# A change to a kernel

A Trainium2 kernel in raw Bass. Each change is traced through the code before it is run; then its result is given, and at the end why.

## The inputs

From the reference program:

~~~python
D_MODEL = 1024
BATCH = 1
SEQ = 512
DEPTH = 2
GRID_W = 64
Q_BLOCK = 128
RET_CHUNK = 128
NORM_EPS = 1e-6
DIFF_HEADS = 4
DIFF_HEAD_DIM = 64
DIFF_V_DIM = 2 * DIFF_HEAD_DIM
DIFF_WIDTH = DIFF_HEADS * DIFF_V_DIM
PARTIAL_ROT_DIM = DIFF_HEAD_DIM // 4
PARTIAL_ROPE_THETA = 500000.0
RET_HEADS = 4
RET_KEY_DIM = 128
RET_VAL_DIM = 128
RET_WIDTH = RET_HEADS * RET_VAL_DIM
RET_ROPE_THETA = 10000.0
GQA_Q_HEADS = 8
GQA_KV_HEADS = 2
GQA_GROUP = GQA_Q_HEADS // GQA_KV_HEADS
GQA_HEAD_DIM = 64
GQA_WIDTH = GQA_Q_HEADS * GQA_HEAD_DIM
AXIAL_DIM = GQA_HEAD_DIM // 2
AXIAL_ROPE_THETA = 10000.0
N_BRANCHES = 3
BRANCH_WIDTH = 512
D_FF = 4 * D_MODEL
IN_COLS = 7424
CTX_LEN = 256
D_MIX = D_MODEL
F_GROUPS = 4
F_GROUP_DIM = 64
F_WIDTH = F_GROUPS * F_GROUP_DIM
MLA_HEADS = 8
QK_NOPE_DIM = 64
QK_ROPE_DIM = 32
V_HEAD_DIM = 64
MLA_WIDTH = MLA_HEADS * V_HEAD_DIM
Q_LORA_RANK = 256
KV_LORA_RANK = 128
CONV_WIDTH = D_MIX - F_WIDTH - MLA_WIDTH
CONV_KERNEL = 31
N_MOD = 6
EPS = 1e-6
def setup_inputs(seed=0):
    out = dict(first_inputs(seed))
    for name, value in second_inputs(seed + 1).items():
        if name != "x":
            out[name + "_2"] = value
    return out
def setup_inputs(seed=0):
    import zlib
    import numpy as np
    out = dict(_drawn_inputs(seed))
    spreads = {}
    factors = {'diff_q_norm': 5.298,
     'diff_k_norm': 5.998,
     'diff_subln': 5.267,
     'ret_group_norm': 7.385,
     'gqa_q_norm': 8.0,
     'gqa_k_norm': 8.0,
     'ctx_2': 8.0,
     'c_ctx_2': 3.646,
     'b_mod_2': 5.203,
     'norm1_g_2': 8.0,
     'q_norm_g_2': 8.0,
     'w_uq_2': 3.764,
     'kv_norm_g_2': 8.0,
     'b_dw_2': 33.455,
     'conv_ln_g_2': 8.0,
     'conv_ln_b_2': 39.998,
     'norm2_g_2': 3.433}
    for name, (base, spread) in spreads.items():
        noise = np.random.default_rng([zlib.crc32(name.encode()), seed]).standard_normal(out[name].shape)
        drawn = base * np.exp(spread * noise) if base else spread * noise
        out[name] = __import__('jax').numpy.asarray(drawn.astype(out[name].dtype))
    for name, factor in factors.items():
        out[name] = (out[name] * factor).astype(out[name].dtype)
    return out
~~~

## The kernel

This version passes the check below. Parts that the changes do not touch are left out, as marked.

~~~python
import math
from contextlib import ExitStack
import numpy as np
import concourse.bass as bass
from concourse import mybir
F32 = mybir.dt.float32
F32R = mybir.dt.float32r
ACT = mybir.ActivationFunctionType
ALU = mybir.AluOpType
AX = mybir.AxisListType
P = 128
SEQ = 512
CTX = 256
ALL = SEQ + CTX
D = 1024
KT = D // P
DEPTH = 2
GRID_W = 64
# ... lines 19 to 26 left out
QUARTERS = 4
RAW = 4
HI_AHEAD, LO_AHEAD = 3, 2
PARTS = 4
TOEPLITZ = SEQ + SEQ - P
ROW = {}
# ... lines 33 to 42 left out
class Seq:
    def __init__(self):
        self.n = 0
# ... lines 46 to 51 stand in the diff
                 layer=None, maps=None, n=None, norm=None, pair=None, part=None, qt=None, root=None, rope=None,
                 scale=None, score=None, slot=None, sq=None, t=None, table=None, tap=None, tile=None, tiles=None,
                 use=None, v=None, what=None):
        self.name, self.width = name, width
        self.aux, self.branch, self.chunk, self.column, self.columns, self.d = aux, branch, chunk, column, columns, d
        self.dst, self.gain, self.gate_reuse, self.h, self.hd, self.head = dst, gain, gate_reuse, h, hd, head
        self.index, self.jt, self.kind, self.last, self.layer, self.maps = index, jt, kind, last, layer, maps
        self.n, self.norm, self.pair, self.part, self.qt, self.root = n, norm, pair, part, qt, root
        self.rope, self.scale, self.score, self.slot, self.sq, self.t = rope, scale, score, slot, sq, t
        self.table, self.tap, self.tile, self.tiles, self.use, self.v = table, tap, tile, tiles, use, v
        self.what = what
# ... lines 63 to 67 left out
def head_schedule(layer, num):
    events, ends = [], []
    def put(at, name, **more):
        s = Step(name, **more)
        events.append((at, len(events), s))
        return s
    def project(use, columns, **more):
        n = len(ends)
        at, apart = (n, 2) if n < 2 else (PARTS * n, 1)
        whole = Step("project", use=use, columns=columns, layer=layer, **more)
        for i in range(PARTS - 1):
            put(at + apart * i, "part", index=i, head=whole)
        events.append((at + apart * (PARTS - 1), len(events), whole))
        ends.append(at + apart * (PARTS - 1) + 1)
        return ends[-1]
    def between_units(at, place):
# ... lines 84 to 90 stand in the diff
            at = end + 1.5
            put(at, "head_norm", rope=r)
# ... lines 93 to 100 stand in the diff
    def finish(at, att, kind, h):
        if kind == "ret":
            mean = put(at + 2, "ret_mean", head=att)
            put(at + 2.3, "ret_centred", head=mean)
            put(at + 2.6, "ret_square", head=att).mean = mean
        final = put(at + 3.6, "final", head=att)
# ... lines 107 to 111 left out
    for use in ("k", 0, "v", 1, 2, 3):
# ... lines 113 to 122 left out
        hd = num["head"]()
        diffs.append(hd)
        for dst, column, name in (("q", DIFF_Q, "diff_q_norm"), ("k", DIFF_K, "diff_k_norm")):
# ... lines 126 to 129 left out
        hd = num["head"]()
        rets.append(hd)
        for dst, column, scale in (("q", RET_Q, 1.0), ("k", RET_K, P ** -0.5)):
# ... lines 133 to 138 left out
        hd = diffs[part] if kind == "diff" else None
# ... lines 140 to 155 left out
        at = UNIT_START + UNIT_SPACE * unit + 1.05
        starts.append([at, at + 0.3, at + UNIT_SPACE, at + UNIT_SPACE + 0.3])
    for at in RET_SCORES:
        starts.append([at + 1.4 * t for t in range(4)])
    for h, places in enumerate(starts):
        at = places[0]
# ... lines 162 to 172 left out
    at = ends[-1]
# ... lines 174 to 180 left out
def number_steps(order, num, last):
    for s in order:
        name = s.name
        if name == "part" and s.index == 0:
# ... lines 185 to 191 stand in the diff
                s.earlier_turn, last["value_tile"] = last["value_turn"], s.tile
            if s.use == "swish":
                s.swish, s.earlier_tile = num["swish"](), last["swish_tile"]
                last["swish_tile"] = s.tile
        elif name == "head_norm":
            s.rope.sum_aux = num["aux"]()
        elif name == "head_root":
            s.rope.root = num["root"]()
# ... lines 200 to 208 stand in the diff
        elif name == "value_turn":
            s.turn, s.tile = num["turn"](), last["value_tile"]
            last["value_turn"] = s.turn
            s.free_after = -1 if s.hd is None else last.get(("attend", s.hd - 2), -1)
# ... lines 213 to 271 left out
            s.chunk, s.tile = num["chunk"](), num["tile"]()
# ... lines 273 to 288 left out
def mixer_schedule(last):
# ... lines 290 to 293 left out
    def chunk(use, column, slot=0):
# ... lines 295 to 297 left out
    def rotate(h):
# ... lines 299 to 427 left out
            mark["normed", s.what] = s.normed + s.tiles
        elif s.name == "rank_square":
            s.sq = s.norm.sq = num["sq"](s.norm.tiles)
# ... lines 431 to 438 left out
class Plan:
    def __init__(self):
        num = self.num = {k: Seq() for k in (
# ... lines 442 to 448 stand in the diff
            s = Step("layer", layer=layer)
            s.norm1 = self.norm(KT)
            s.heads = number_steps(head_schedule(layer, num), num, last)
            s.heads_split_end = num["split"].n
            s.out = self.linear(KT)
            s.norm2 = self.norm(KT)
            s.mlp = self.linear(2 * KT * QUARTERS)
            s.mlp.tile_m = num["mlp_tile"](KT * QUARTERS)
            self.layers.append(s)
        self.param_aux = num["aux"]()
        self.first_chunks, self.first_tiles = num["chunk"].n, num["tile"].n
# ... lines 460 to 470 left out
            s.mlp.tile_m = num["mlp_tile"](KT * QUARTERS)
            self.second.append(s)
        self.final = self.norm(KT, "mid", SEQ)
        for parts, after in ((self.layers, self.second[0].norm1), (self.second, self.final)):
# ... lines 475 to 479 left out
    def norm(self, tiles, bank="aux", width=SEQ):
        n = self.num
        return Step("norm", tiles=tiles, width=width, sq=n["sq"](tiles), aux=n[bank](), root=n["root"](), v=n["split"](tiles),
                    chunk=n["chunk"].n, tile=n["tile"].n, norm=n["norm"]())
# ... lines 484 to 486 left out
def constants():
    f = np.float32
    pos = np.arange(SEQ, dtype=f)
    def angles(p, dim, theta):
        inv = (f(theta) ** (-np.arange(0, dim, 2, dtype=f) / f(dim))).astype(f)
        return (p[:, None] * inv[None, :]).astype(f).astype(np.float64)
    def table(blocks):
        cos, sin = np.ones((P, SEQ)), np.zeros((P, SEQ))
        rot = np.zeros((P, P))
        for at, ang in blocks:
# ... lines 497 to 505 stand in the diff
    ret = angles(pos, P, 10000.0)
    row = angles(np.floor(pos / GRID_W), 32, 10000.0)
    col = angles(pos % GRID_W, 32, 10000.0)
    tables = [table([(0, partial), (64, partial)]), table([(0, ret)]),
# ... lines 510 to 516 stand in the diff
    ang = np.concatenate([np.floor(pos / GRID_W)[:, None] * inv, (pos % GRID_W)[:, None] * inv], axis=-1)
    ang = ang.astype(f).astype(np.float64)
    mcos, msin, mrot = np.ones((P, SEQ)), np.zeros((P, SEQ)), np.zeros((P, P))
    for half in range(2):
        mcos[64 + 16 * half:80 + 16 * half, :SEQ] = np.cos(ang).T
        msin[64 + 16 * half:80 + 16 * half, :SEQ] = (2 * half - 1) * np.sin(ang).T
# ... lines 523 to 531 left out
def build(nc, a, out):
    plan = Plan()
    ctx = ExitStack()
    with ctx:
        def sb(name, shape, dt=F32, scope=ctx):
            return scope.enter_context(nc.sbuf_tensor(name, shape, dt))
        def sem(name):
            return ctx.enter_context(nc.semaphore(name))
# ... lines 540 to 550 left out
        mod = sb("mod", [P, DEPTH, MOD_COLS, 2])
        silu = sb("silu", [P, KT, 2])
# ... lines 553 to 559 stand in the diff
        sb("place_of_b0", [P, 7 * SEQ], scope=turn)
        gw0 = sb("gw0", [P, 4, SEQ], scope=turn)
# ... lines 562 to 564 left out
        bhi = sb("bhi", [P, 12, SEQ], F32R, one_scope)
# ... lines 566 to 568 left out
        sq = sb("sq", [P, 2, SEQ], scope=one_scope)
        root = sb("root", [P, 2, SEQ], scope=one_scope)
        rawb = sb("rawb", [P, 2, SEQ], scope=one_scope)
        vst = rawb
        ropes = sb("ropes", [P, 6, SEQ], scope=one_scope)
        lag = sb("lag", [P, TOEPLITZ], scope=one_scope)
        halves_mask = sb("halves_mask", [P, 2], scope=one_scope)
        small = sb("small", [P, 16 + 8 + 4], scope=one_scope)
# ... lines 577 to 585 left out
        head_scope = ExitStack()
# ... lines 587 to 592 left out
        t1, t2 = turned[:, 0], turned[:, 1]
        dlag = turned[:, :, :].rearrange("p a b -> p (a b)")[:, 0:TOEPLITZ]
        probs = sb("probs", [P, 4, SEQ], scope=head_scope)
        fo = sb("fo", [P, SEQ], scope=head_scope)
        fsq = sb("fsq", [P, SEQ], scope=head_scope)
        gq = sb("gq", [P, 4, SEQ], scope=head_scope)
        gk = sb("gk", [P, SEQ], scope=head_scope)
# ... lines 600 to 605 stand in the diff
        glo = sb("glo", [P, KT, SEQ], F32R, merge_scope)
        sb("place_of_fsq", [P, SEQ], scope=merge_scope)
# ... lines 608 to 614 left out
        turn = ExitStack()
# ... lines 616 to 629 left out
        turn = ExitStack()
# ... lines 631 to 635 left out
        turn = ExitStack()
# ... lines 637 to 642 left out
        turn = ExitStack()
# ... lines 644 to 648 left out
        turn = ExitStack()
# ... lines 650 to 671 left out
        ps = ctx.enter_context(nc.psum_tensor("ps", [P, 8, 512], F32))
        AUX, SCORE, TURN, ATT = 2, 4, 6, 7
        TURNED, OUT = 4, 6
# ... lines 675 to 683 left out
        bank_evac = [sem(f"bank_evac{b}") for b in range(2)]
        aux_free = [sem(f"aux_free{b}") for b in range(2)]
# ... lines 686 to 691 stand in the diff
        fsq_ready, fsq_used, mean_done, gqa_hi = sem("fsq_ready"), sem("fsq_used"), sem("mean_done"), sem("gqa_hi")
        v_ready, hi_ready, lo_ready = sem("v_ready"), sem("hi_ready"), sem("lo_ready")
# ... lines 694 to 702 left out
        mod_made, mod_kept, mod_turned = sem("mod_made"), sem("mod_kept"), sem("mod_turned")
# ... lines 704 to 726 left out
        def bank_done(eng, sems, n):
            eng.wait_ge(sems[n % 2], n // 2 + 1)
# ... lines 729 to 745 left out
        def _(sp):
            for half in range(2):
                cols = slice(D // 2 * half, D // 2 * (half + 1))
                sp.dma_start(xrow[:, :, cols], a["x"][0][:, cols].rearrange("(t p) d -> p t d", p=P)).then_inc(x_in[half], 16)
            def rows(name, view, at=0, width=P):
                n = view.shape[0]
                sp.dma_start(prow[ROW[name]:ROW[name] + n, at:at + width], view).then_inc(param_in, 16)
# ... lines 753 to 766 left out
            for l in range(DEPTH):
                for i, name in enumerate(("ret_decay_fwd", "ret_decay_bwd")):
                    at = (2 * l + i) * RET_HEADS
                    sp.dma_start(drow[0:1, at:at + RET_HEADS], a[name][l:l + 1]).then_inc(param_in, 16)
                    n += 1
            assert n == PARAM_DMAS
            def slot(chunk):
                if chunk >= RAW:
                    sp.wait_ge(chunk_done, chunk - RAW + 1)
# ... lines 776 to 780 left out
            def second_constants():
                sp.dma_start(crow[:, :, :], a["ctx_2"][0].rearrange("(t p) d -> p t d", p=P)).then_inc(second_in, 16)
# ... lines 783 to 786 left out
                sp.dma_start(mats2[:, :, :], a["mats2"].rearrange("m p c -> p m c")).then_inc(second_in, 16)
                sp.dma_start(dft_features[:, :], a["dft_features"]).then_inc(second_in, 16)
            def static_weights(l):
                sp.dma_start(wuq[:, :, :], a["w_uq_2"][l].rearrange("(k p) c -> p k c", p=P)).then_inc(static_in, 16)
                sp.dma_start(wukv[:, :, :], a["w_ukv_2"][l].rearrange("p (h c) -> p h c", c=P)).then_inc(static_in, 16)
                sp.dma_start(wfour[:, :, :], a["w_fourier_2"][l].rearrange("(k p) c -> p k c", p=P))\
                    .then_inc(static_in, 16)
                sp.dma_start(wpw[:, :, :], a["w_pw2_2"][l].rearrange("(k p) c -> p k c", p=P)).then_inc(static_in, 16)
            def mlp_chunks(first, w_in, w_out, w_mod=None, l=0):
                w1 = w_in.rearrange("(k p) c -> p k c", p=P)
                def quarter(q):
                    for half in range(2):
                        with sp.Fori(0, KT // RAW) as i:
                            for n in range(RAW):
# ... lines 801 to 803 left out
                                sp.wait_ge(chunk_done, 2 * KT * q + RAW * i + (at - RAW + 1))
                                if half == 0:
                                    src = w1[:, :, bass.ds(P * KT * q + P * j, P)]
                                else:
                                    src = w_out[bass.ds(D * q, D), bass.ds(P * j, P)].rearrange("(k p) c -> p k c", p=P)
                                sp.dma_start(wraw[:, r, :].rearrange("p (k c) -> p k c", c=P), src)\
                                  .then_inc(raw_in[r], 16)
                                if w_mod is not None and n:
                                    c = P * MOD_GROUP * (2 * KT // RAW * q + i) + P * (MOD_GROUP * KT // RAW * half + n - 1)
                                    made = MOD_GROUP * (2 * KT // RAW * q + i)
                                    sp.wait_ge(mod_made, made + (l * MOD_COLS + MOD_GROUP * KT // RAW * half + n))
                                    sp.dma_start(mod_raw[:, n - 1], w_mod[:, :, bass.ds(c, P)])\
                                      .then_inc(mod_in[n - 1], 16)
                if w_mod is not None and l == DEPTH - 1:
                    quarter(0)
                    sp.dma_start(mla_ropes[:, :, :], a["mla_ropes"].rearrange("m p c -> p m c")).then_inc(static_in, 16)
# ... lines 820 to 826 left out
            def tables():
                sp.dma_start(halves_mask[:, :], a["halves_mask"]).then_inc(const_in, 16)
                sp.dma_start(ropes[:, :, :], a["ropes"].rearrange("m p c -> p m c")).then_inc(const_in, 16)
                sp.dma_start(lag[:, :], a["lag"]).then_inc(const_in, 16)
            halves = 0
            for s in plan.layers:
                l = s.layer
                def half_chunk(chunk, dst, first, second):
                    nonlocal halves
                    r = slot(chunk)
                    view = dst(wraw[:, r, :])
                    sp.dma_start(view[0], first).then_inc(half_in, 16)
# ... lines 839 to 844 stand in the diff
                        if whole.chunk == RAW:
                            tables()
                        if whole.kind == "pair":
                            w, at = a["w_in"][l].rearrange("(k p) c -> p k c", p=P), whole.columns
                            half_chunk(whole.chunk, lambda x: [
                                x.rearrange("p (k two c) -> p k two c", two=2, c=64)[:, :, i] for i in range(2)],
# ... lines 851 to 856 stand in the diff
                            w = w.rearrange("(g j p) c -> g p j c", g=2, p=64)
                            half_chunk(step.chunk, lambda x: [
                                x[64 * g:64 * (g + 1)].rearrange("p (k c) -> p k c", c=2 * P) for g in range(2)], w[0], w[1])
                        else:
# ... lines 861 to 868 stand in the diff
                        second_constants()
                mlp_chunks(s.mlp.chunk, a["w_mlp_in"][l], a["w_mlp_out"][l],
# ... lines 871 to 874 left out
            for s in plan.second:
                l = s.layer
                if l:
                    before = plan.second[l - 1]
                    sp.wait_ge(chunk_done, before.out.chunk + 1)
# ... lines 880 to 885 left out
                rotations = [step for step in s.mixer if step.name == "head_rotate"]
                def rotation(step):
                    bank_done(sp, bank_evac, step.source)
                    for to, start in ((64, 80), (80, 64)):
                        sp.dma_start(sq2[to:to + 16, 1, 0:SEQ], sq2[start:start + 16, 0, 0:SEQ]).then_inc(mla_rot_in, 16)
# ... lines 891 to 895 left out
                sp.wait_ge(chunk_done, last_in + 1)
                for i in range(2):
                    sp.dma_start(dft[:, i], a["dft_positions"][i].rearrange("(k p) c -> p k c", p=P)).then_inc(dft_in, 16)
# ... lines 899 to 904 left out
            sp.wait_ge(y_ready, KT)
            sp.dma_start(out[0].rearrange("(t p) d -> p t d", p=P), yrow[:, :, :]).then_inc(out_done, 16)
            sp.wait_ge(out_done, 16)
        @block.gpsimd
        def _(pool):
            pool.memset(ones_row[:, :], 1.0).then_inc(pool_const, 1)
            pool.memset(ident[:, :], 0.0).then_inc(pool_const, 1)
            pool.wait_ge(pool_const, 2)
# ... lines 913 to 918 stand in the diff
            pool.memset(k2[QK:QK + 1, :, :], 1.0).then_inc(second_const, 1)
        @block.tensor
        def _(pe):
            def chunk_product(bank, slot, width, tile, x_hi, x_lo, ks, part=None, split=None, ready=None):
                whs = whi[:, slot].rearrange("p (k c) -> p k c", c=width)[:, :, tile * P:(tile + 1) * P]
                wls = wlo[:, slot].rearrange("p (k c) -> p k c", c=width)[:, :, tile * P:(tile + 1) * P]
                n = len(ks)
                for i, k in enumerate(ks):
                    if part is not None and i not in part:
                        continue
                    if split is not None:
                        pe.wait_ge(lo_ready, split + k + 1)
# ... lines 931 to 936 left out
            def pair_product(outs, chunks, x_hi, x_lo, width, split):
                parts = [[w[:, chunk % RAW].rearrange("p (k c) -> p k c", c=P) for w in (whi, wlo)] for chunk in chunks]
                for k in range(KT):
                    pe.wait_ge(lo_ready, split + k + 1)
# ... lines 941 to 951 left out
            def turn_x(k):
# ... lines 953 to 956 left out
                for t in range(4):
                    last = pe.transpose(ps[:, k % 2, P * t:P * (t + 1)], xrow[:, t, P * k:P * (k + 1)], ident[:, :])
# ... lines 959 to 965 stand in the diff
            for k in range(3, KT):
                first_sum(k - 3)
# ... lines 968 to 970 left out
            pe.matmul(ps[:, SCORE, 0:16], ones_row[:, :], drow[:, :], start=True, stop=True).then_inc(par_turned, 1)
            for k in range(KT - 3, KT):
                first_sum(k)
# ... lines 974 to 985 stand in the diff
                for i in range(2):
                    for k in range(4):
                        for t in range(2):
                            at = 256 * (k % 2) + P * t
                            last = pe.transpose(ps[:, SCORE + 2 * i + k // 2, at:at + P],
                                                crow[:, t, P * (4 * i + k):P * (4 * i + k + 1)], ident[:, :])
                    last.then_inc(context_turned, 1)
                bank_wait(pe, aux_free, plan.param_aux)
# ... lines 994 to 1005 left out
            def mod_turn(group):
                pe.wait_ge(mod_kept, MOD_GROUP * group + 2 * MOD_GROUP)
                for c in range(MOD_GROUP):
                    last = pe.transpose(ps[:, ATT, P * c:P * (c + 1)], mod_rows[:, P * c:P * (c + 1)], ident[:, :])
                last.then_inc(mod_turned, 1)
# ... lines 1011 to 1017 stand in the diff
                for lo, ready, before in ((0, early_lo, 0), (CTX, lo_ready, n.v)):
# ... lines 1019 to 1030 left out
            for s in plan.layers:
                if s.layer:
                    first_pair(s.norm1)
                for step in s.heads:
# ... lines 1035 to 1037 left out
                    if step.name in ("part", "project"):
                        whole, i = (step.head, step.index) if step.name == "part" else (step, PARTS - 1)
                        if i == 0:
                            pe.wait_ge(w_split, whole.chunk + 1)
                            bank_wait(pe, bank_evac, whole.tile)
                        last = chunk_product(ps[:, whole.tile % 2], whole.chunk % RAW, P, 0, uhi, ulo, range(KT),
                                             range(KT * i // PARTS, KT * (i + 1) // PARTS),
                                             s.norm1.v if whole.chunk == s.norm1.chunk else None)
                        if step.name == "project":
                            last.then_inc(chunk_done, 1)
                            if whole.chunk == 1:
                                small_products()
                    elif step.name == "head_norm":
# ... lines 1051 to 1057 stand in the diff
                        if r.normed:
                            pe.wait_ge(qn_ready, r.norm + 1)
                        else:
# ... lines 1061 to 1067 stand in the diff
                        if step.turn:
                            pe.wait_ge(turn_evac, step.turn)
# ... lines 1070 to 1072 left out
                    elif step.name == "score":
                        pe.wait_ge(rope_done, step.ropes_done)
# ... lines 1075 to 1081 left out
                    elif step.name == "ret_score":
                        if step.jt == 0:
                            pe.wait_ge(rope_done, step.ropes_done)
# ... lines 1085 to 1110 left out
                                                 stop=(t == 3))
                        last.then_inc(attended, 1)
# ... lines 1113 to 1124 stand in the diff
                        pe.wait_ge(att_free if step.n == 2 else lo_ready, step.ready)
                        for t in range(2):
                            bank_wait(pe, aux_free, step.aux + t)
                            last = chunk_product(ps[:, AUX + (step.aux + t) % 2], step.chunk % RAW, 2 * P, t, bhi, blo,
# ... lines 1129 to 1135 left out
                with pe.Fori(0, KT // RAW) as i:
                    for b in range(RAW):
# ... lines 1138 to 1140 left out
                        chunk_product(ps[:, tile % 2], chunk % RAW, P, 0, ghi, glo, range(KT),
                                      split=s.heads_split_end - KT if b == 0 else None).then_inc(chunk_done, 1)
# ... lines 1143 to 1186 left out
                if s is plan.layers[0]:
# ... lines 1188 to 1204 left out
                    mods(q, 1, 1, RAW - 2)
                    bank_wait(pe, aux_free, n.aux)
# ... lines 1207 to 1213 stand in the diff
            def wide_chunk_product(out, slot, x_hi, x_lo, parts, ready=None, ks=range(KT)):
                whs = whi[:, slot].rearrange("p (k c) -> p k c", c=P)
                wls = wlo[:, slot].rearrange("p (k c) -> p k c", c=P)
                for k in ks:
                    if ready is not None and k in ready:
# ... lines 1219 to 1229 left out
            def wide_norm(n):
                pe.wait_ge(sq_used, n.sq + n.tiles)
# ... lines 1232 to 1237 left out
            def context_norm(n):
                pe.wait_ge(sq_used, n.sq + n.tiles)
# ... lines 1240 to 1256 left out
            for s in plan.second:
# ... lines 1258 to 1261 left out
                for step in s.mixer:
# ... lines 1263 to 1283 left out
                    elif name == "rank_norm":
                        bank_wait(pe, bank_evac, step.tile)
                        for j in range(step.tiles):
# ... lines 1287 to 1290 left out
                            last.then_inc(sq_used, 1)
# ... lines 1292 to 1391 left out
                    elif name == "mla_attend":
# ... lines 1393 to 1399 left out
                        own, other, ones = slice(lo, lo + 64), slice(64 - lo, P - lo), mats2[:, 0, 0:64]
# ... lines 1401 to 1513 left out
        def _(act):
# ... lines 1515 to 1528 left out
            table = ["exp"]
# ... lines 1530 to 1549 left out
            def squares(n, first, chunk, dst, src, width):
                def tile_square(i, b):
                    tile, slot = first + b, (n.sq + b) % 2
# ... lines 1553 to 1559 left out
                whole = KT // RAW - (chunk + KT + HI_AHEAD > plan.chunks)
# ... lines 1561 to 1568 left out
            def part_squares(n, turn, dst, src, cut, width):
                def tile_square(j, lo, hi):
                    slot = (n.sq + j) % 2
# ... lines 1572 to 1658 left out
            def norm(n, between=None):
# ... lines 1660 to 1669 left out
            for s in plan.layers:
# ... lines 1671 to 1679 left out
                for step in s.heads:
# ... lines 1681 to 1730 left out
                    elif step.name == "turned":
# ... lines 1732 to 1734 left out
                        dst = gw[step.index] if step.score.kind == "gqa" else wT
# ... lines 1736 to 1778 left out
                for j in range(KT):
                    tile = s.out.tile + j
                    act.wait_ge(bank_evac[tile % 2], tile // 2 + 1)
                    gain = ROW["mlp_norm"] + KT * s.layer + j
# ... lines 1783 to 1838 left out
            for s in plan.second:
# ... lines 1840 to 1844 left out
                for step in s.mixer:
                    name, w = step.name, step.width
                    if name == "in":
                        act.wait_ge(chunk_done, step.chunk + 1)
                        src = ring(step.tile)
# ... lines 1850 to 1861 left out
                        else:
                            dst = {"fourier": zf[:, step.slot], "q": cq[:, step.slot], "kv": ckv, "kr": vst2[:, 1]}[step.use]
# ... lines 1864 to 1917 left out
                    elif name == "mla_turned":
# ... lines 1919 to 1922 left out
                        dst = wTx[:, step.index] if step.kind == "main" else wTc[:, :, :].rearrange("p k q -> p (k q)")
                        act.activation(dst, bank, ACT.Exp).then_inc(turned_free[step.turned % 2], 1)
                    elif name == "mla_out":
# ... lines 1926 to 1928 left out
                        src = ps[:, OUT:OUT + 2, :].rearrange("p b c -> p (b c)")
# ... lines 1930 to 2013 left out
        def _(dve):
            dve.sem_inc(m_lo, 2)
            links = [0]
            def link(ins):
                links[0] += 1
                ins.then_inc(dve_linked, 1)
                dve.wait_ge(dve_linked, links[0])
# ... lines 2021 to 2064 left out
            def rest(n, dst, hi, v=None):
                dve.wait_ge(hi_ready, n + 1)
                dve.tensor_tensor(dst, vst[:, n % 2] if v is None else v, hi.bitcast(F32), ALU.subtract).then_inc(lo_ready, 1)
# ... lines 2068 to 2074 left out
            def sum_square(n, total, squared, i, b, width):
                slot = (n.sq + b) % 2
                dve.wait_ge(sq_ready, RAW * i + (n.sq + b + 1))
                if not isinstance(i, int) or n.sq + b + RAW * i > 0:
                    dve.wait_ge(sq_used, RAW * i + (n.sq + b))
                dve.tensor_tensor(total, total, squared[:, slot, 0:width], ALU.add).then_inc(sq_used, 1)
            def add_tile(n, j, last=False):
                hj = h[:, bass.ds(j, 1), :]
                to = hh[:, bass.ds(j, 1), 0:SEQ] if last else hj
                dve.tensor_tensor(to, hj, ps[:, n % 2:n % 2 + 1], ALU.add).then_inc(bank_evac[n % 2], 1)
# ... lines 2085 to 2088 left out
            def part_sum(total, squared, n, j, lo, hi, turn=0):
                if lo == 0 and j == KT - 1:
                    dve.wait_ge(early_summed, 2 * turn + 1)
                else:
                    dve.wait_ge(sq_used, n.sq + (KT - 2 if lo == 0 else j))
                return dve.tensor_tensor(total[:, lo:hi], total[:, lo:hi], squared[:, (n.sq + j) % 2, lo:hi], ALU.add)
            def norm_in_halves(n, gain, finish):
                dve.wait_ge(early_root, 1)
                for lo, made, rounded, split, before in ((0, early_v, early_hi, early_lo, 0),
                                                         (CTX, v_ready, hi_ready, lo_ready, n.v)):
                    hi = lo + CTX
                    def rest(j):
                        dve.wait_ge(rounded, before + j + 1)
                        dve.tensor_tensor(ulo[:, j, lo:hi], vst[:, (n.v + j) % 2, lo:hi], uhi[:, j, lo:hi].bitcast(F32),
                                          ALU.subtract).then_inc(split, 1)
                    if lo:
                        inverse_root(n.root)
                    for j in range(KT):
                        if j >= 2:
                            dve.wait_ge(split, before + j - 1)
# ... lines 2109 to 2115 left out
            def norm(n, gain):
# ... lines 2117 to 2132 left out
            for s in plan.layers:
                l = s.layer
                if l:
                    n, before = s.norm1, plan.layers[l - 1]
                    def finish(j):
                        if j == 1:
                            half_added(n, KT - 1, 1, chunk_done, n.chunk).then_inc(bank_evac[(n.tile + 1) % 2], 1)
                        else:
                            dve.wait_ge(sq_ready, n.sq + KT)
                            part_sum(root[:, n.root % 2], sq, n, KT - 1, CTX, SEQ).then_inc(sq_used, 1)
# ... lines 2143 to 2148 left out
                for step in s.heads:
# ... lines 2150 to 2155 left out
                    elif step.name == "head_scale":
# ... lines 2157 to 2159 left out
                        dve.scalar_tensor_tensor(rawb[:, r.n % 2], rawb[:, r.n % 2], par[:, r.gain:r.gain + 1],
                                                 root[:, r.root % 2], ALU.mult, ALU.mult).then_inc(qn_ready, 1)
                    elif step.name == "roped":
                        r = step.rope
                        if r.normed:
                            dve.wait_ge(qn_ready, r.norm + 1)
                        else:
# ... lines 2167 to 2176 stand in the diff
                            dst = gq[:, r.slot] if r.dst == "gq" else gk[:, :]
                        else:
                            dst = qb[:, r.hd % 2] if r.dst == "q" else kb[:, r.hd % 2]
                        dve.tensor_tensor(dst, t1, t2, ALU.add).then_inc(rope_done, 1)
                        dve.wait_ge(rope_done, r.rot + 1)
# ... lines 2182 to 2223 left out
                    elif step.name == "attended" and step.head.kind == "gqa":
                        tile = BRANCH_TILES["gqa"][step.head.h]
                        dve.wait_ge(gqa_hi, step.head.gqa + 1)
                        dve.tensor_tensor(blo[:, tile], ps[:, ATT], bhi[:, tile].bitcast(F32), ALU.subtract)\
                            .then_inc(att_free, 1)
                    elif step.name == "ret_centred":
                        mean = step.head
                        dve.wait_ge(mean_done, mean.mean + 1)
                        dve.scalar_tensor_tensor(fo[:, :], ps[:, AUX + mean.aux % 2], -1.0 / P, fo[:, :], ALU.mult,
                                                 ALU.add)\
                            .then_inc(aux_free[mean.aux % 2], 1)
# ... lines 2235 to 2253 left out
                    elif step.name == "gate":
# ... lines 2255 to 2257 left out
                        dst = acc[:, step.t] if step.index == 0 else mst[:, step.t]
                        dve.tensor_tensor(dst, sgm[:, step.t], ps[:, AUX + aux % 2], ALU.mult)\
                            .then_inc(aux_free[aux % 2], 1)
# ... lines 2261 to 2271 left out
                for j in range(KT):
                    lo_before(s.out.chunk + j)
                    dve.wait_ge(chunk_done, s.out.chunk + j + 1)
                    tile, gain = s.out.tile + j, ROW["mlp_norm"] + KT * l + j
# ... lines 2276 to 2281 left out
                def mods(b, l, group):
                    made = 2 * KT // RAW * QUARTERS * l + group
                    if b == RAW - 2:
                        for c in range(MOD_GROUP):
                            dve.wait_ge(mod_made, MOD_GROUP * made + (c + 1 + MOD_GROUP))
                            dve.tensor_copy(mod_rows[:, P * c:P * (c + 1)], ps[:, SCORE + c, 0:P]).then_inc(mod_kept, 1)
# ... lines 2288 to 2402 left out
            def add_tile(s, n, j, which):
                for v, (lo, hi) in enumerate(pieces(s.width)):
                    hj = hh[:, bass.ds(j, 1), lo:hi]
                    gate = mod[:, s.layer, bass.ds(KT * which + j, 1), v:v + 1]
                    last = dve.scalar_tensor_tensor(hj, ring(n)[:, lo:hi].unsqueeze(1), gate, hj, ALU.mult, ALU.add)
                last.then_inc(bank_evac[n % 2], 1)
            for s in plan.second:
# ... lines 2410 to 2418 left out
                for step in s.mixer:
# ... lines 2420 to 2494 left out
                    elif name == "tap":
# ... lines 2496 to 2504 left out
                        else:
                            dve.wait_ge(dve_linked, last_tap)
                            ins = dve.scalar_tensor_tensor(total, x, g, total, ALU.mult, ALU.add)
# ... lines 2508 to 2629 left out
~~~

## The check

Each version is built for the chip and then run in the instruction-level simulator with its race detector on. The run must end, and the outputs must be finite and agree with the reference within bounds. A version can fail by a data race, a semaphore race, a deadlock, NaN or inf, wrong values, a read of memory that it has not written, or a refusal by the build. The simulator fills memory that was never written with NaN and refuses most reads of bytes that still belong to an earlier tile.

## Change 1, to the kernel above

~~~diff
--- before.py
+++ after.py
@@ -46,6 +46,9 @@
     def __call__(self, count=1):
         self.n += count
         return self.n - count
+GRID = 2
+SWAPS = [[(at + n * (1 - half), at + n * half, n) for at in starts for half in range(2)]
+         for starts, n in (((0, 64), 8), ((0,), 64))]
 class Step:
     def __init__(self, name, width=0, aux=None, branch=None, chunk=None, column=None, columns=None, d=None, dst=None,
                  gain=None, gate_reuse=None, h=None, hd=None, head=None, index=None, jt=None, kind=None, last=None,
@@ -84,7 +87,9 @@
         n = max(0, math.ceil((at - place - UNIT_START) / UNIT_SPACE))
         return UNIT_START + UNIT_SPACE * n + place if n < 32 and at > UNIT_START else at
     def rope(dst, slot, table, hd=None, gain=None):
-        return Step("rope", dst=dst, slot=slot, table=table, hd=hd, gain=gain)
+        r = Step("rope", dst=dst, slot=slot, table=table, hd=hd, gain=gain)
+        r.normed = gain is not None
+        return r
     def turn_about(end, r):
         at = end + 0.5
         if r.gain is not None:
@@ -93,8 +98,12 @@
             put(at + 0.4, "head_root", rope=r)
             put(at + 0.9, "head_scale", rope=r)
             at += 2
-        put(at, "rotate", rope=r)
-        put(between_units(at + 0.4, 1.9), "roped", rope=r)
+        if r.table == GRID:
+            put(at, "rotate", rope=r)
+            at += 0.4
+        else:
+            at += 1.4 if r.normed else 1.6
+        put(between_units(at, 1.9), "roped", rope=r)
     def value(end, kind, hd=None):
         s = put(end + 1.5, "value_turn", kind=kind, hd=hd)
         put(end + 1.9, "value_turned", head=s)
@@ -185,7 +194,7 @@
             s.head.chunk, s.head.tile = num["chunk"](), num["tile"]()
         elif name == "project":
             if s.use in ("normed", "plain"):
-                s.rope.n, s.rope.tile, s.rope.normed = num["rope"](), s.tile, s.use == "normed"
+                s.rope.n, s.rope.tile = num["rope"](), s.tile
             if s.use == "normed":
                 s.rope.sq = num["sq"]()
             if s.use == "value":
@@ -200,9 +209,13 @@
         elif name == "head_scale":
             s.rope.norm = num["normed"]()
         elif name == "rotate":
-            s.rope.rot_aux, s.rope.rot = num["aux"](), num["rot"]()
+            s.rope.rot_aux, s.rope.turn = num["aux"](), num["rope_turn"]()
         elif name == "roped":
             r = s.rope
+            r.rot = num["rot"]()
+            if r.table != GRID:
+                r.swap = num["swap"]()
+                r.rot_in = num["rot_in"](len(SWAPS[r.table])) + len(SWAPS[r.table])
             r.free_after = 0 if r.hd is None else last.get(("scored", r.hd - 2), 0)
             place = (r.dst, r.slot) if r.hd is None else r.hd
             last["ropes", place] = r.rot + 1
@@ -442,7 +455,7 @@
             "max head chunk tile rope sq value swish aux root normed rot turn decay unit pair w attend final_sq "
             "conv_in conv_done conv_normed ring y key_rope mla_rope mla_peak mla_column mla_row query_round key_round mla_turned mla_att mla_out mid "
             "rank_normed "
-            "gqa mean split final gate norm norm_tile mlp_tile residual x_turn").split()}
+            "gqa swap rot_in rope_turn mean split final gate norm norm_tile mlp_tile residual x_turn").split()}
         last = {"value_turn": -1, "swish_tile": -1, "final": -1}
         self.layers = []
         for layer in range(DEPTH):
@@ -497,9 +510,9 @@
             n = ang.shape[1]
             for half in range(2):
                 cos[at + half * n:at + (half + 1) * n] = np.cos(ang).T
-                sin[at + half * n:at + (half + 1) * n] = np.sin(ang).T
+                sin[at + half * n:at + (half + 1) * n] = (2 * half - 1) * np.sin(ang).T
             for j in range(n):
-                rot[at + n + j, at + j] = -1.0
+                rot[at + n + j, at + j] = 1.0
                 rot[at + j, at + n + j] = 1.0
         return cos, sin, rot
     partial = angles(pos, 16, 500000.0)
@@ -510,7 +523,7 @@
               table([(0, row), (32, col), (64, row), (96, col)])]
     ropes = np.stack([t[i] for t in tables for i in range(2)]).astype(f)
     halves = np.kron(np.eye(2), np.ones((64, 64)))
-    mats = np.stack([t[2] for t in tables] + [halves, np.ones((P, P))]).astype(f)
+    mats = np.stack([tables[GRID][2], halves, np.ones((P, P))]).astype(f)
     x = np.arange(TOEPLITZ)[None, :] - (SEQ - P) - np.arange(P)[:, None]
     mask = np.kron(np.eye(2), np.ones((64, 1)))
     inv = (f(10000.0) ** (-np.arange(0, 16, 2, dtype=f) / f(16))).astype(f)
@@ -553,7 +566,8 @@
         silu_parts = sb("silu_parts", [P, KT, 32])
         one_scope = ExitStack()
         h = sb("h", [P, KT, SEQ], scope=one_scope)
-        mats = sb("mats", [P, 5, P], scope=one_scope)
+        mats = sb("mats", [P, 3, P], scope=one_scope)
+        sb("room", [P, 2 * P], scope=one_scope)
         uhi = sb("uhi", [P, KT, SEQ], F32R, one_scope)
         ulo = sb("ulo", [P, KT, SEQ], F32R, one_scope)
         turn = ExitStack()
@@ -600,6 +614,7 @@
         gv = sb("gv", [P, 4, P], scope=head_scope)
         wT = sb("wT", [P, 4, SEQ], scope=head_scope)
         decay = sb("decay", [P, TOEPLITZ], scope=head_scope)
+        rotated = sb("rotated", [P, SEQ], scope=head_scope)
         head_scope.close()
         merge_scope = ExitStack()
         ghi = sb("ghi", [P, KT, SEQ], F32R, merge_scope)
@@ -686,6 +701,7 @@
         score_free = [sem(f"score_free{b}") for b in range(2)]
         turn_evac, att_free = sem("turn_evac"), sem("att_free")
         sq_ready, sq_used, rstd_ready, qn_ready = sem("sq_ready"), sem("sq_used"), sem("rstd_ready"), sem("qn_ready")
+        rot_in, rotated_clear = sem("rot_in"), sem("rotated_clear")
         rot_done, rope_done, turn_done, score_done = sem("rot_done"), sem("rope_done"), sem("turn_done"), sem("score_done")
         max_ready, weights_ready, attended = sem("max_ready"), sem("weights_ready"), sem("attended")
         swish_ready, decay_sum, decay_ready = sem("swish_ready"), sem("decay_sum"), sem("decay_ready")
@@ -839,6 +855,20 @@
                     halves += 1
                     sp.wait_ge(half_in, 16 * halves)
                     sp.dma_start(view[1], second).then_inc(raw_in[r], 16)
+                ropes_of = {step.chunk: step.rope for step in s.heads if step.name == "project" and step.rope
+                            and step.rope.table != GRID}
+                def rotations(chunk):
+                    if chunk not in ropes_of:
+                        return
+                    r = ropes_of[chunk]
+                    if r.normed:
+                        sp.wait_ge(qn_ready, r.norm + 1)
+                    else:
+                        bank_done(sp, bank_evac, r.tile)
+                    sp.wait_ge(rope_done, r.rot)
+                    sp.wait_ge(rotated_clear, l + 1)
+                    for to, start, n in SWAPS[r.table]:
+                        sp.dma_start(rotated[to:to + n, :], rawb[start:start + n, r.n % 2, :]).then_inc(rot_in, 16)
                 for step in s.heads:
                     if step.name == "part" and step.index == 0:
                         whole = step.head
@@ -851,6 +881,7 @@
                                 w[:, :, at:at + 64], w[:, :, at + 256:at + 320])
                         else:
                             column_chunk(whole.chunk, a["w_in"][l], whole.columns)
+                        rotations(whole.chunk - RAW)
                     elif step.name == "branch":
                         w = a["w_branch"][l, step.n][:, 2 * P * step.pair:2 * P * (step.pair + 1)]
                         if step.n == 2:
@@ -861,8 +892,10 @@
                             r = slot(step.chunk)
                             sp.dma_start(wraw[:, r, :].rearrange("p (k c) -> p k c", c=2 * P),
                                          w.rearrange("(k p) c -> p k c", p=P)).then_inc(raw_in[r], 16)
+                        rotations(step.chunk - RAW)
                     elif step.name == "gate":
                         column_chunk(step.chunk, a["w_in"][l], GATES + D * step.n + P * step.d)
+                        rotations(step.chunk - RAW)
                 for j in range(KT):
                     column_chunk(s.out.chunk + j, a["w_out"][l], P * j)
                     if s is plan.layers[-1] and j == RAW:
@@ -913,6 +946,9 @@
             pool.affine_select(out=ident[:, :], in_=ident[:, :], compare_op=ALU.not_equal, fill=1.0, base=0,
                                pattern=[[-1, P]], channel_multiplier=1).then_inc(pool_const, 1)
             pool.wait_ge(pool_const, 3)
+            pool.memset(rotated[:, :], 0.0).then_inc(rotated_clear, 1)
+            pool.wait_ge(mod_turned, 2 * KT // RAW * QUARTERS)
+            pool.memset(rotated[:, :], 0.0).then_inc(rotated_clear, 1)
             pool.wait_ge(mod_turned, 2 * KT // RAW * QUARTERS * DEPTH)
             pool.memset(columns[:, :], 0.0).then_inc(second_const, 1)
             pool.wait_ge(second_const, 1)
@@ -959,7 +995,7 @@
                 last.then_inc(x_turned, 1)
             def first_sum(k):
                 pe.wait_ge(sq_ready, k + 1)
-                pe.matmul(ps[:, AUX, :], mats[:, 4, :], sq[:, k % 2], start=(k == 0), stop=(k == KT - 1)).then_inc(sq_used, 1)
+                pe.matmul(ps[:, AUX, :], mats[:, 2, :], sq[:, k % 2], start=(k == 0), stop=(k == KT - 1)).then_inc(sq_used, 1)
             for k in range(3):
                 turn_x(k)
             pe.wait_ge(mats_in, 16)
@@ -974,12 +1010,12 @@
             pe.sem_inc(norm_summed, 1)
             def small_products():
                 pe.wait_ge(small_sums, 1)
-                pe.matmul(ps[:, SCORE + 1, 0:4], mats[:, 4, :], small[:, 16:20], start=True, stop=True)\
+                pe.matmul(ps[:, SCORE + 1, 0:4], mats[:, 2, :], small[:, 16:20], start=True, stop=True)\
                     .then_inc(par_turned, 1)
             def norm(n):
                 pe.wait_ge(sq_used, n.sq + n.tiles)
                 bank_wait(pe, aux_free, n.aux)
-                pe.matmul(ps[:, AUX + n.aux % 2], mats[:, 4, :], root[:, n.root % 2], start=True, stop=True)\
+                pe.matmul(ps[:, AUX + n.aux % 2], mats[:, 2, :], root[:, n.root % 2], start=True, stop=True)\
                     .then_inc(norm_summed, 1)
             def turn_context():
                 pe.wait_ge(second_in, 16 * SECOND_DMAS)
@@ -1011,7 +1047,7 @@
             pe.sem_inc(mod_made, MOD_GROUP)
             def half_norm(n):
                 pe.wait_ge(sq_used, n.sq + n.tiles)
-                pe.matmul(ps[:, AUX + n.aux % 2, CTX:SEQ], mats[:, 4, :], root[:, n.root % 2, CTX:SEQ], start=True, stop=True)\
+                pe.matmul(ps[:, AUX + n.aux % 2, CTX:SEQ], mats[:, 2, :], root[:, n.root % 2, CTX:SEQ], start=True, stop=True)\
                     .then_inc(norm_summed, 1)
             def first_pair(n):
                 pe.wait_ge(w_split, n.chunk + 2)
@@ -1051,7 +1087,7 @@
                         r = step.rope
                         pe.wait_ge(sq_ready, r.sq + 1)
                         bank_wait(pe, aux_free, r.sum_aux)
-                        pe.matmul(ps[:, AUX + r.sum_aux % 2], mats[:, 3, :], sq[:, r.sq % 2], start=True, stop=True)\
+                        pe.matmul(ps[:, AUX + r.sum_aux % 2], mats[:, 1, :], sq[:, r.sq % 2], start=True, stop=True)\
                             .then_inc(sq_used, 1)
                     elif step.name == "rotate":
                         r = step.rope
@@ -1061,7 +1097,7 @@
                             bank_done(pe, bank_evac, r.tile)
                         bank_wait(pe, aux_free, r.rot_aux)
                         src = rawb[:, r.n % 2]
-                        pe.matmul(ps[:, AUX + r.rot_aux % 2], mats[:, r.table, :], src, start=True, stop=True)\
+                        pe.matmul(ps[:, AUX + r.rot_aux % 2], mats[:, 0, :], src, start=True, stop=True)\
                             .then_inc(rot_done, 1)
                     elif step.name == "value_turn":
                         bank_done(pe, bank_evac, step.tile)
@@ -1113,12 +1149,12 @@
                     elif step.name == "ret_mean":
                         pe.wait_ge(att_free, step.head.att + 1)
                         bank_wait(pe, aux_free, step.aux)
-                        pe.matmul(ps[:, AUX + step.aux % 2], mats[:, 4, :], fo[:, :], start=True, stop=True)\
+                        pe.matmul(ps[:, AUX + step.aux % 2], mats[:, 2, :], fo[:, :], start=True, stop=True)\
                             .then_inc(mean_done, 1)
                     elif step.name == "final":
                         pe.wait_ge(fsq_ready, step.head.final_sq + 1)
                         bank_wait(pe, aux_free, step.aux)
-                        pe.matmul(ps[:, AUX + step.aux % 2], mats[:, 4, :], fsq[:, :], start=True, stop=True)\
+                        pe.matmul(ps[:, AUX + step.aux % 2], mats[:, 2, :], fsq[:, :], start=True, stop=True)\
                             .then_inc(fsq_used, 1)
                     elif step.name == "branch":
                         pe.wait_ge(w_split, step.chunk + 1)
@@ -1207,7 +1243,7 @@
                     bank_wait(pe, aux_free, n.aux + 1)
                     down_half(KT - 2, 1).then_inc(chunk_done, 1)
                     pe.wait_ge(early_summed, 2)
-                    pe.matmul(ps[:, n.tile % 2, 0:CTX], mats[:, 4, :], root[:, n.root % 2, 0:CTX], start=True, stop=True)\
+                    pe.matmul(ps[:, n.tile % 2, 0:CTX], mats[:, 2, :], root[:, n.root % 2, 0:CTX], start=True, stop=True)\
                         .then_inc(early_normed, 1)
                     mods(q, 1, 1, RAW - 1)
                     down_half(KT - 1, 1).then_inc(chunk_done, 1)
@@ -2167,10 +2203,14 @@
                             bank_done(dve, bank_evac, r.tile)
                         src = rawb[:, r.n % 2]
                         link(dve.tensor_tensor(t1, src, ropes[:, 2 * r.table], ALU.mult))
-                        dve.wait_ge(rot_done, r.rot + 1)
-                        dve.tensor_tensor(t2, ps[:, AUX + r.rot_aux % 2], ropes[:, 2 * r.table + 1], ALU.mult)\
-                            .then_inc(aux_free[r.rot_aux % 2], 1)
-                        bank_done(dve, aux_free, r.rot_aux)
+                        if r.table == GRID:
+                            dve.wait_ge(rot_done, r.turn + 1)
+                            dve.tensor_tensor(t2, ps[:, AUX + r.rot_aux % 2], ropes[:, 2 * r.table + 1], ALU.mult)\
+                                .then_inc(aux_free[r.rot_aux % 2], 1)
+                            bank_done(dve, aux_free, r.rot_aux)
+                        else:
+                            dve.wait_ge(rot_in, 16 * r.rot_in)
+                            link(dve.tensor_tensor(t2, rotated[:, :], ropes[:, 2 * r.table + 1], ALU.mult))
                         if r.free_after:
                             dve.wait_ge(score_done, r.free_after)
                         if r.hd is None:
~~~

### Trace

1. The diff in order.
- `GRID = 2` and `SWAPS` are added.
- `rope()` sets `normed`.
- `turn_about` emits `rotate` only for table 2 and moves `roped`.
- `number_steps` moves `rot` to `roped` and adds `turn`, `swap` and `rot_in`.
- `constants` puts a sign into `sin`, makes `rot` all +1, and cuts `mats` from 5 matrices to 3.
- SBUF: `mats` is [P, 3, P], `room` is [P, 256], and `rotated` is [P, 512] at the end of `head_scope`.
- Semaphores `rot_in` and `rotated_clear` are added.
- SP gains `rotations`, called behind part, branch and gate loads.
- Pool gains two memsets of `rotated`.
- PE matrix indices go 4 to 2, 3 to 1 and `r.table` to 0.
- DVE `roped` takes `t2` from PSUM only for GRID, else from `rotated`.

2. Do the swaps equal the old product? The old product gave out[at+j] = -src[at+n+j] and out[at+n+j] = src[at+j]. For table 0, `SWAPS` is (8,0,8), (0,8,8), (72,64,8), (64,72,8): `rotated[8:16]` = raw[0:8] and `rotated[0:8]` = raw[8:16]. `sin` is now -sin for half 0 and +sin for half 1, so row `at+j` gets -sin·src[at+8+j]. This matches. Table 1 gives (64,0,64), (0,64,64), correct for the 64 retention angles. GRID keeps the matmul with +1 entries and takes its sign from `sin`; it is applied once.

3. Are the matrix indices consistent? The new stack is [GRID rotation, halves, ones]. `head_norm` uses 1, and every printed ones product uses 2: `first_sum`, `small_products`, `norm`, `half_norm`, `ret_mean`, `final` and the early half product. The rotation uses 0. Any further use in an unprinted line cannot be seen. `mats` shrinks by 2·128·4 = 1024 bytes per partition and `room` adds 1024, so later offsets in `one_scope` stay.

4. What lies in rows not swapped? For table 0, rows 16..63 and 80..127 of `rotated` are multiplied by `sin` = 0, and NaN·0 would be NaN. Pool zeroes all 128 rows first, and SP waits `rotated_clear` >= l + 1 before its DMAs. DVE reads after `rot_in`, so the memset is ordered before the read. After a retention head those rows hold finite values, and a finite value times zero is zero.

5. Do the numbers agree between SP and DVE? SP goes in chunk order and `rot`/`rot_in` in `roped` order. Normal projections end 4 apart. A normed swap is placed at E+1.5+2+1.4 = E+4.9, a plain one at E+0.5+1.6 = E+2.1, a normed grid one at E+3.9. Does a plain rope overtake the normed one before it? With the next end at E+4, the plain one is at E+6.1, later than E+4.9. `between_units` rounds up monotonically, and ties keep insertion order. The orders coincide.

6. Does the count on `rot_in` identify the right DMAs? The first table 0 rope has `rot_in` = 0+4, so DVE waits for 64; the next waits for 128. A retention rope adds 2, so 32. The Trainium skill warns that two DMAs sharing a semaphore can fill an intermediate threshold. Here the wait asks for the sum of all DMAs issued so far. The next group starts only after `sp.wait_ge(rope_done, r.rot)`, and that rope had waited for the previous total. No later increment can stand in.

7. WAR on `rotated`: DVE reads it inside `link(...)`, which waits for completion, and then the add increments `rope_done`. SP waits for `r.rot` such increments before overwriting. Closed. The DMAs of one rope write disjoint rows.

8. RAW on `rawb`: for a normed rope SP waits `qn_ready` >= `r.norm + 1`, incremented by the scaling instruction itself. For a plain one it uses `bank_done` on `bank_evac`, the condition PE used before. WAR on `rawb`: the DMA read ends before `rot_in` is full, hence before `rope_done` for that rope. The ACT wait before reusing the slot is left out. `rope_done` keeps its count, one per rope in the same order.

9. Aux banks: `rotate` took one aux per rope; the 8 diff and 8 retention ropes per layer no longer take one. That is 16, so parity is kept; counts come from `num["aux"]`. DVE increments `aux_free` only in the GRID branch, matching the allocations. PE increments `rot_done` once per GRID rope and DVE waits for `r.turn + 1`, numbered in `rotate`. Consistent.

10. Can SP stall the pipeline for ever? `rotations(chunk - RAW)` runs after chunk c+4 has been queued, so c+1 to c+4 are available. SP then waits for `qn_ready` of c (about E+3.4) and for the earlier rope. PE needs chunk c+5 only from about E+16. ACT splits up to `HI_AHEAD` = 3 ahead, so it wants c+5 around chunk c+2, about E+4 to E+8. `qn_ready` is earlier. The earlier rope is due at E+0.9 plus rounding up to one unit. `UNIT_SPACE` is left out, so the margin is finite but not provable. The last ropes are followed by branch or gate chunks, which also call `rotations`, so none is skipped.

11. Pool waits: does `rotated_clear` reach 2 before layer 1 ropes? The threshold is 2·8//4·4 = 16. The SP loops load 4 groups per quarter and 4 quarters, 16 groups per layer. The existing wait for 32 shows the whole count is reached. Whether group 15 is turned inside layer 0's MLP, rather than a trip late in layer 1, depends on unprinted calls. The printed PE tail calls `mods(q, 1, 1, RAW - 1)`. A late turn would deadlock; the printed lines do not show one.

12. Does either memset hit live bytes? `rotated` sits behind `decay` in `head_scope`, whose space is shared with the merge and setup scopes. The first memset waits only for `pool_const` 3, so it is safe only where no setup buffer covers those bytes. The second follows PE's last layer 0 transpose. That orders it after layer 0's DVE reads of `rotated`, through `mod_kept` in DVE order. Later SP writes stand behind `rotated_clear` 2. The overlapping offsets are left out.

13. Space and legality: `head_scope` grows by 2048 bytes per partition; the total cannot be formed. The DMAs copy F32 to F32 with partitions in dim 0, which SP may do. The DVE operands `rotated` and `ropes` both start at partition 0 in SBUF. Pool touches SBUF only.

14. Weighing: arithmetic, numbering and handshakes agree. What remains is the aliasing of the memsets and the timing of the sixteenth `mod_turned`, neither shown as faulty. The riskiest new access is the DMA overwrite of `rotated`, closed by `sp.wait_ge(rope_done, r.rot)`. The forecast is that the version will pass, with a race at a memset as the main alternative.

Verdict before the run: it passes the check (chance of passing: 72 in 100).

### Result

The version passed the check. It also gave the right result on a Trainium2 chip.

## Why change 1 passed

A near version read memory that it had not written, or went out of bounds:

~~~text
RuntimeError: Attempt to read data for sbuf tensor rotated (id: 57) accessed memory that's partially uninitialized
~~~

From that version to this one:

~~~diff
--- before.py
+++ after.py
@@ -702,5 +702,5 @@
         turn_evac, att_free = sem("turn_evac"), sem("att_free")
         sq_ready, sq_used, rstd_ready, qn_ready = sem("sq_ready"), sem("sq_used"), sem("rstd_ready"), sem("qn_ready")
-        rot_in = sem("rot_in")
+        rot_in, rotated_clear = sem("rot_in"), sem("rotated_clear")
         rot_done, rope_done, turn_done, score_done = sem("rot_done"), sem("rope_done"), sem("turn_done"), sem("score_done")
         max_ready, weights_ready, attended = sem("max_ready"), sem("weights_ready"), sem("attended")
@@ -867,4 +867,5 @@
                         bank_done(sp, bank_evac, r.tile)
                     sp.wait_ge(rope_done, r.rot)
+                    sp.wait_ge(rotated_clear, l + 1)
                     for to, start, n in SWAPS[r.table]:
                         sp.dma_start(rotated[to:to + n, :], rawb[start:start + n, r.n % 2, :]).then_inc(rot_in, 16)
@@ -946,4 +947,7 @@
                                pattern=[[-1, P]], channel_multiplier=1).then_inc(pool_const, 1)
             pool.wait_ge(pool_const, 3)
+            pool.memset(rotated[:, :], 0.0).then_inc(rotated_clear, 1)
+            pool.wait_ge(mod_turned, 2 * KT // RAW * QUARTERS)
+            pool.memset(rotated[:, :], 0.0).then_inc(rotated_clear, 1)
             pool.wait_ge(mod_turned, 2 * KT // RAW * QUARTERS * DEPTH)
             pool.memset(columns[:, :], 0.0).then_inc(second_const, 1)
~~~

The table 0 exchange writes only 32 of the 128 rows of `rotated`: 0..15 and 64..79, by four DMAs of 8 rows. The DVE then reads `rotated[:, :]` whole. The other 96 rows meet a `sin` of zero, but the read itself needs written bytes, and unwritten ones are NaN in the simulator. The line that keeps this right is `pool.memset(rotated[:, :], 0.0).then_inc(rotated_clear, 1)`, with `sp.wait_ge(rotated_clear, l + 1)` ordering it before the DMAs and, through `rot_in`, before the read.

The near version has the same DMAs and no memset or `rotated_clear`, and its message names this tensor: "sbuf tensor rotated ... partially uninitialized". The reading instruction is not named; likely it is the DVE product in `roped` for table 0. The rule comes from the message and the check's own terms.

The second memset waits on `mod_turned` for 16. It clears bytes that later scopes may reuse in layer 0; a version without that one alone was not run. Reuse of `rotated` between ropes holds because DVE links the product before the add raises `rope_done`, which SP awaits. Each wait on `rot_in` asks for everything issued so far, so the skill's warning about DMAs sharing a semaphore finds no gap. The chip run also gave the right result.

The trace in hindsight. The forecast was right. Step 4 decided it: it named rows 16..63 and 80..127, the memset before the DMAs, and the read behind `rot_in`; the memset before the DMAs is exactly what the near version lacks. Step 10 is false in one number: "`qn_ready` of c (about E+3.4)"; `head_scale` stands at 1.5 + 0.9, so E+2.4, which widens the margin. Steps 11 and 12 rested on left-out lines, the calls of `mod_turn` and the SBUF offsets, and step 10 on the unseen `UNIT_SPACE`. The pass settles these for the simulator: sixteen turns arrive in time, neither memset strikes live bytes, and SP does not stall for ever. The correct chip run agrees.

To carry over. When a full matmul result is replaced by partial row copies into a buffer, check that the rows not copied are written before a full-height read, even where a zero multiplies them, and that the clear is ordered before both the copies and the read.
